# A change to a kernel

A Trainium2 kernel in raw Bass. Each change is traced through the code before it is run; then its result is given, and at the end why.

## The inputs

From the reference program:

~~~python
D_MODEL = 1024
BATCH = 1
SEQ = 1024
DEPTH = 2
CHUNK = 64
N_MIXERS = 3
HEAD_DIM = 64
ROPE_THETA = 10000.0
NORM_EPS = 1e-6
SWA_HEADS = D_MODEL // HEAD_DIM
SWA_KV_HEADS = SWA_HEADS // 8
SWA_GROUP = SWA_HEADS // SWA_KV_HEADS
SWA_WINDOW = 128
SWA_WINDOW_CHUNKS = SWA_WINDOW // CHUNK
SWA_KEYS = SWA_WINDOW_CHUNKS * CHUNK
SWA_Q_WIDTH = SWA_HEADS * HEAD_DIM
SWA_KV_WIDTH = SWA_KV_HEADS * HEAD_DIM
GMLP_BLOCK = 128
GMLP_WIDTH = 2 * D_MODEL
GMLP_GROUPS = 8
GMLP_GROUP_WIDTH = GMLP_WIDTH // GMLP_GROUPS
SB_HEADS = D_MODEL // HEAD_DIM
SB_BLOCK = 128
MLP_HIDDEN = 4 * D_MODEL
N_SWA_LAYERS = (DEPTH + N_MIXERS - 1) // N_MIXERS
N_GMLP_LAYERS = (DEPTH + N_MIXERS - 2) // N_MIXERS
N_SB_LAYERS = (DEPTH + N_MIXERS - 3) // N_MIXERS
MAX_POS_OFFSET = 4096
kernel_name = 'hybrid_chunk_causal_swa_gmlp_stickbreaking_trunk'
~~~

The reference program's inputs, by name, type and shape:

~~~text
x: float32 [1, 1024, 1024]
c: float32 [1, 1024]
positions: int32 [1, 1024]
norm1_gain: float32 [2, 1024]
norm2_gain: float32 [2, 1024]
mod_w: float32 [2, 1024, 6144]
mod_b: float32 [2, 6144]
swa_w_qkv: float32 [1, 1024, 1280]
swa_q_gain: float32 [1, 64]
swa_k_gain: float32 [1, 64]
swa_sinks: float32 [1, 16]
swa_w_o: float32 [1, 1024, 1024]
gmlp_w_uv: float32 [1, 1024, 4096]
gmlp_v_gain: float32 [1, 2048]
gmlp_w_s: float32 [1, 8, 128, 128]
gmlp_s_bias: float32 [1, 8, 128]
gmlp_w_o: float32 [1, 2048, 1024]
sb_w_qkv: float32 [0, 1024, 3072]
sb_w_o: float32 [0, 1024, 1024]
mlp_w1: float32 [2, 1024, 4096]
mlp_w2: float32 [2, 4096, 1024]
~~~

## The kernel

This version passes the check below. Parts that the changes do not touch are left out, as marked.

~~~python
import concourse.bass as bass
from concourse import mybir
from contextlib import ExitStack
D = 1024
S = 1024
P = 128
KC = D // P
HALF = 512
HEADS, KV, HD = 16, 2, 64
GROUP = HEADS // KV
CHUNK = 64
NCH = S // CHUNK
PAD = CHUNK
# ... lines 14 to 17 left out
EPS = 1e-6
MAGIC = 12582912.0
TWO_PI_1 = 6.28125
TWO_PI_2 = 0.0019350051879882812
TWO_PI_3 = 3.019915981956753e-07
# ... lines 23 to 29 stand in the diff
U_MLP = [U_WO + KC, 0]
U_GV = U_MLP[0] + MLP_UNITS
U_GU = U_GV + VCH
U_MLP[1] = U_GU + 2 * 2 * KC
UNITS = U_MLP[1] + MLP_UNITS
SKIPPED = KC * FAST
W_MLP = [U_MLP[0], U_MLP[1] + SKIPPED]
# ... lines 37 to 48 left out
def build(nc, x_in, c_in, pos_in, weights, mod_w, cols, mats, ws_in, bias_in, q_dram, v_dram, out):
# ... lines 50 to 54 left out
    with ctx:
        def sb(name, shape, dt=f32, where=ctx):
            return where.enter_context(nc.sbuf_tensor(name, shape, dt))
        def sem(name):
            return ctx.enter_context(nc.semaphore(name))
        x = sb("x", [P, KC, S])
        w_raw = sb("w_raw", [P, 2, KC, P])
        w_hi = sb("w_hi", [P, 2, KC, P], f32r)
        w_lo = sb("w_lo", [P, 2, KC, P], f32r)
        ident = sb("ident", [P, P])
# ... lines 65 to 77 left out
        h_hi = sb("h_hi", [P, KC, S], f32r)
        h_lo = sb("h_lo", [P, KC, S], f32r)
        with ExitStack() as attn:
            kf = sb("kf", [HD, KV, PAD + S], f32, attn)
            vt = sb("vt", [P, PAD + S], f32, attn)
            v_s = sb("v_s", [P, NCH, P], f32, attn)
            with ExitStack() as rope:
                cos = sb("cos", [P, S], f32, rope)
                sin = sb("sin", [P, S], f32, rope)
                qa = sb("qa", [P, 2, S], f32, rope)
                qb = sb("qb", [P, 2, S], f32, rope)
                oa = sb("oa", [P, 2, S], f32, rope)
                ob = sb("ob", [P, 2, S], f32, rope)
# ... lines 91 to 114 left out
        tmp = sb("tmp", [P, 2, S])
        mod_t = sb("mod_t", [P, 2, S])
        sumsq = mod_t[:, 1, :]
        pp = [ctx.enter_context(nc.psum_tensor(f"pp{i}", [P, S], f32)) for i in range(4)]
# ... lines 119 to 121 left out
        kgain = colt[:, o + 2:o + 3]
        qgain_a, qgain_b = qgain[:, 0:1], qgain[:, 1:2]
# ... lines 124 to 127 left out
        sel_q = colt[:, sink0 + 8:sink0 + 12]
        sel_k = colt[:, sink0 + 12:sink0 + 14]
        raw_in = [sem("raw_in0"), sem("raw_in1")]
        hi_done, lo_done = sem("hi_done"), sem("lo_done")
        gemm = sem("gemm")
        evac = [sem("evac0"), sem("evac1")]
# ... lines 134 to 138 left out
        cexp, angle, trig = sem("cexp"), sem("angle"), sem("trig")
        mt_in = [sem("mt_in0"), sem("mt_in1")]
        mt_used = sem("mt_used")
        mf_used = sem("mf_used")
        mod_mm, mod_done = sem("mod_mm"), sem("mod_done")
        sq_done, ss_done = sem("sq_done"), sem("ss_done")
        half_mm, xa_done = sem("half_mm"), sem("xa_done")
        sqa_done, ssa_done = sem("sqa_done"), sem("ssa_done")
        ss_mm, sd_done, rs_done = sem("ss_mm"), sem("sd_done"), sem("rs_done")
        rb_done, bc_done = sem("rb_done"), sem("bc_done")
# ... lines 149 to 156 stand in the diff
        sc_mm, p_max, p_exp, p_tot = sem("sc_mm"), sem("p_max"), sem("p_exp"), sem("p_tot")
        p_sum, p_norm, p_tr = sem("p_sum"), sem("p_norm"), sem("p_tr")
        p_cp = [sem("p_cp0"), sem("p_cp1")]
        vw, pv_mm, o_hi, o_lo = (sem(n) for n in ("vw", "pv_mm", "o_hi", "o_lo"))
        sinks_in, vw_zero = sem("sinks_in"), sem("vw_zero")
# ... lines 162 to 185 left out
        def columns_of(half):
            return slice(HALF * half, HALF * half + HALF)
# ... lines 188 to 192 left out
        def down_weight(w, t0, t1):
            slot = 1 if t0 < 4 else 0
# ... lines 195 to 205 left out
        def mlp_pair(layer, g, h):
            return g * 4 + (U_MLP[layer] // 2 + 2 * h)
# ... lines 208 to 213 left out
        def _(sp):
            sp.dma_start(cond[:, 0, :], c_in).then_inc(c_ld, 16)
            sp.dma_start(colt[:, :], cols).then_inc(const_in, 16)
            sp.dma_start(ones[:, :], mats[:, 1, :]).then_inc(const_in, 16)
            sp.dma_start(ident[:, :], mats[:, 0, :]).then_inc(const_in, 16)
            sp.dma_start(qa[:, 0, :].bitcast(i32), pos_in).then_inc(pos_s, 16)
            for i in range(4):
                sp.dma_start(x[:, 2 * i:2 * i + 2, :], x_in[:, 2 * i:2 * i + 2, :]).then_inc(x_ld[i], 16)
# ... lines 222 to 228 stand in the diff
                sp.dma_start(w_raw[:, s, :, :], weights[pair * 2 + (s + skip)]).then_inc(raw_in[s], 16)
            def load_down(layer, g, h, q):
                s = 1 - q % 2
                if q < 2:
                    sp.wait_ge(lo_done, mlp_pair(layer, g, h) * 2 + (4 + q))
                else:
                    sp.wait_ge(d_lo, phase(layer, g, h, 4 * DOWN_PAIRS, 4 * (q - 1) + 1))
                sp.dma_start(w_raw[:, s, :, :].rearrange("p (m c) f -> p m c f", m=2),
                             weights[bass.ds(g * 16 + (W_MLP[layer] + KC + 2 * q), 2), :, 4 * h:4 * h + 4, :]
                             .rearrange("m p c f -> p m c f")).then_inc(d_in[s], 16)
            def load_up(layer, g, h, r):
                n = 4 * h + r
                s = r % 2
                pair = g * 4 + (U_MLP[layer] // 2 + n // 2)
                if r == 2:
                    sp.wait_ge(d_lo, phase(layer, g, h, 4 * DOWN_PAIRS, 1))
                elif r == 5:
                    sp.wait_ge(d_lo, phase(layer, g, h, 4 * DOWN_PAIRS, 4 * 3 + 1))
                else:
                    sp.wait_ge(lo_done, pair * 2 + (s - 1))
                sp.dma_start(w_raw[:, s, :, :],
                             weights[g * 16 + (W_MLP[layer] + n + KC * (n // KC))]).then_inc(raw_in[s], 16)
            def load_mlp(layer):
                sp.wait_ge(lo_done, U_MLP[layer] + 1)
                with sp.Fori(0, FAST) as g:
                    for h in range(2):
                        for r in (2, 3, 4):
                            load_up(layer, g, h, r)
                        for q in range(DOWN_PAIRS):
                            load_down(layer, g, h, q)
# ... lines 259 to 292 stand in the diff
            with sp.Fori(U_MLP[0] // 2 + 4 * FAST + 1, U_MLP[1] // 2 + 1) as pair:
                for s in range(2):
                    load_block(pair, s, SKIPPED)
            load_mlp(1)
            with sp.Fori(U_MLP[1] // 2 + 4 * FAST + 1, UNITS // 2) as pair:
                for s in range(2):
                    load_block(pair, s, 2 * SKIPPED)
            for n in range(KC):
                sp.wait_ge(evac[n % 2], (UNITS - KC + n) // 2 + 1)
                sp.dma_start(out[n], x[:, n, :]).then_inc(saved, 16)
            sp.wait_ge(saved, 16 * KC)
        @block.gpsimd
        def _(pool):
            def split_lo(pair, s):
                pool.wait_ge(hi_done, pair * 2 + (s + 1))
                nc.gpsimd.tensor_tensor(out=w_lo[:, s, :, :], in0=w_raw[:, s, :, :],
                                        in1=w_hi[:, s, :, :].bitcast(f32), op=ALU.subtract).then_inc(lo_done, 1)
            nc.gpsimd.memset(kf[:, 0, 0:PAD], 0.0).then_inc(pads, 1)
            nc.gpsimd.memset(kf[:, 1, 0:PAD], 0.0).then_inc(d_lo, 1)
            nc.gpsimd.memset(vt[:, 0:PAD], 0.0).then_inc(pads, 1)
# ... lines 313 to 316 left out
            def normalise(t, b):
                pool.wait_ge(p_sum, t + 1)
                nc.gpsimd.tensor_tensor(out=pr[:, b, :, 0:P], in0=pr[:, b, :, 0:P],
                                        in1=small[:, b, 3, :].unsqueeze(2).to_broadcast([P, 4, P]),
                                        op=ALU.mult).then_inc(p_norm, 1)
# ... lines 322 to 324 left out
            def down_sums(layer, g, h, q):
# ... lines 326 to 330 left out
                nc.gpsimd.tensor_tensor(out=s1, in0=a21, in1=a22, op=ALU.add).then_inc(d_sum, 1)
                nc.gpsimd.tensor_tensor(out=s3, in0=a11, in1=a21, op=ALU.subtract).then_inc(d_sum, 1)
                pool.wait_ge(d_sum, base + 1)
                nc.gpsimd.tensor_tensor(out=s2, in0=s1, in1=a11, op=ALU.subtract).then_inc(d_sum, 1)
                pool.wait_ge(d_sum, base + 3)
                nc.gpsimd.tensor_tensor(out=s4, in0=a12, in1=s2, op=ALU.subtract).then_inc(d_sum, 1)
                pool.wait_ge(d_sum, base + 4)
            def down_low(layer, g, h, q, part):
                pool.wait_ge(d_hi, phase(layer, g, h, 4 * DOWN_PAIRS, 4 * q + part + 1))
                nc.gpsimd.tensor_tensor(out=down_target(w_lo, part), in0=down_source(part, q),
                                        in1=down_target(w_hi, part).bitcast(f32), op=ALU.subtract).then_inc(d_lo, 1)
# ... lines 342 to 365 left out
        def _(act):
            def split_hi(pair, s):
                act.wait_ge(raw_in[s], pair * 16 + 16)
                if not static(pair) or pair:
                    act.wait_ge(gemm, pair * 2 + (s - 1))
                nc.scalar.activation(w_hi[:, s, :, :], w_raw[:, s, :, :], ACT.Copy).then_inc(hi_done, 1)
            def load_mod(q, slot):
                if not static(q) or q >= 2:
                    act.wait_ge(mt_used, q - 1)
                late = 0 if static(q) and q < RING_MLP else 2 * KC
                act.dma_start(mod_t[:, slot, :], mod_w[q + (2 * KC + late)]).then_inc(mt_in[slot], 16)
            def square(k, s):
                nc.scalar.activation(tmp[:, s, :], x[:, bass.ds(k, 1), :].rearrange("p a s -> p (a s)"),
                                     ACT.Square).then_inc(sq_done, 1)
            def deviations(n, half):
                act.wait_ge(ss_mm, 2 * n + half + 1)
                nc.scalar.activation(root[:, 4 * half:4 * half + 4], pp[2][:, HALF * half:HALF * half + 4], ACT.Sqrt,
                                     bias=eps, scale=1.0 / D).then_inc(sd_done, 1)
# ... lines 384 to 390 left out
            def closing(pair, n):
                def square_half(s, half):
                    act.wait_ge(*((evac[s], pair + 1) if half else (xa_done, 2 * n - 1 + s)))
                    nc.scalar.activation(tmp[:, s, columns_of(half)], x[:, KC - 2 + s, columns_of(half)],
                                         ACT.Square).then_inc(sq_done if half else sqa_done, 1)
# ... lines 396 to 404 left out
                act.wait_ge(gemm, pair * 2 + 1)
# ... lines 406 to 409 left out
                act.wait_ge(gemm, pair * 2 + 2)
# ... lines 411 to 417 left out
                with act.Fori(0, KC // 2) as i:
# ... lines 419 to 421 left out
            nc.scalar.activation(cond[:, 1, :], cond[:, 0, :], ACT.Exp, scale=-1.0).then_inc(cexp, 1)
# ... lines 423 to 426 left out
                    act.wait_ge(ss_done, k - 1)
                square(k, k % 2)
            act.wait_ge(const_in, 48)
            for half in range(2):
                deviations(0, half)
# ... lines 432 to 500 stand in the diff
                act.wait_ge(p_max, t + 1)
                if not static(t) or t >= 4:
                    act.wait_ge(p_tr, t - 3)
                for r in range(4):
                    ins = nc.scalar.activation(pr[:, b, r, lo:], sc[:, r // 2, r % 2, lo:], ACT.Exp,
                                               bias=small[:, b, 0, r:r + 1])
                ins.then_inc(p_exp, 1)
            def probs_copy(t, n):
# ... lines 509 to 511 left out
                nc.scalar.activation(pt[:, 1, :], pp[1][:, HALF:], ACT.Copy).then_inc(p_cp[1], 1)
            def out_high(n, e):
                act.wait_ge(pv_mm, n * 2 + 2)
                nc.scalar.activation(h_hi[:, :, bass.ds(n * CHUNK, CHUNK)],
                                     pp[2][:, HALF * e:HALF * e + HALF].rearrange("p (h t) -> p h t", t=CHUNK),
                                     ACT.Copy).then_inc(o_hi, 1)
            def window(n, e):
                if not static(n) or n >= 2:
                    act.wait_ge(pv_mm, n * 2 - 2)
                nc.scalar.activation(v_w[:, e, :].rearrange("p (g c) -> p g c", g=2)[:, :, 0:HD],
                                     v_s[:, bass.ds(n, 1), :].rearrange("p a (g c) -> p (a g) c", g=KV),
                                     ACT.Copy).then_inc(vw, 1)
# ... lines 524 to 533 left out
            act.wait_ge(v_cp, 4)
# ... lines 535 to 543 left out
            def residual(pair0, first=0, count=4, split=True, squares=True):
                with act.Fori(first, first + count) as i:
                    for s in range(2):
                        if split:
                            act.wait_ge(gemm, (i + pair0) * 2 + (s + 1))
                            split_hi(i + (pair0 + 1), s)
                        if squares:
                            act.wait_ge(evac[s], i + (pair0 + 1))
# ... lines 552 to 558 left out
            def down_high(layer, g, h, q, part):
# ... lines 560 to 565 left out
                else:
                    act.wait_ge(gemm, mlp_pair(layer, g, h) * 2 + (4 if part < 2 else 5))
                nc.scalar.activation(down_target(w_hi, part), down_source(part, q), ACT.Copy).then_inc(d_hi, 1)
            def up_relu(layer, g, h, r):
                s = r % 2
                act.wait_ge(gemm, mlp_pair(layer, g, h) * 2 + (r + 1))
                src = pp[3] if r == 0 else pp[1 - s]
                nc.scalar.activation(tmp[:, s, :], src[:, :], ACT.Relu).then_inc(relu, 1)
            def quad_high(layer, g, h, i, first, last):
                nc.scalar.activation(c_hi[:, i, first:last, :], c_f[:, i, first:last, :],
                                     ACT.Copy).then_inc(c_high, 1)
# ... lines 577 to 579 left out
            def odd_high(layer, g, h, i):
                act.wait_ge(c_quad, pair_of(layer, g, h, i) * 2 + 2)
                act.wait_ge(evac[1], mlp_pair(layer, g, h) + (i + 1))
# ... lines 583 to 587 left out
            def mlp(layer):
# ... lines 589 to 594 left out
                with act.Fori(0, FAST) as g:
                    for h in range(2):
# ... lines 597 to 603 left out
                        act.wait_ge(gemm, pair * 2 + 2)
# ... lines 605 to 726 left out
        def _(dve):
            chain = [0]
            def own(ins):
                chain[0] += 1
                ins.then_inc(dv, 1)
                dve.wait_ge(dv, chain[0])
# ... lines 733 to 787 left out
            def closing(pair, n, gate):
                def residual_half(s, half):
                    dve.wait_ge(*((gemm, pair * 2 + s + 1) if half else (half_mm, 2 * n - 1 + s)))
                    xn = x[:, KC - 2 + s, columns_of(half)]
                    V.scalar_tensor_tensor(out=xn, in0=pp[s][:, columns_of(half)], scalar=mod[:, gate, KC - 2 + s:KC - 1 + s],
                                           in1=xn, op0=ALU.mult, op1=ALU.add).then_inc(evac[s] if half else xa_done, 1)
                def add_half(s, half):
# ... lines 795 to 797 left out
                    V.tensor_tensor(out=sumsq[:, columns_of(half)], in0=sumsq[:, columns_of(half)],
                                    in1=tmp[:, s, columns_of(half)], op=ALU.add).then_inc(ss_done if half else ssa_done, 1)
                def scaled(k, s, half):
                    if not static(k) or k >= 2:
                        dve.wait_ge(h_done, k + (split_count(n, half, 0) - 2))
                    V.scalar_tensor_tensor(out=tmp[:, s, columns_of(half)],
                                           in0=x[:, bass.ds(k, 1), columns_of(half)].rearrange("p a s -> p (a s)"),
                                           scalar=amp[:, n, bass.ds(k, 1)], in1=pp[2][:, columns_of(half)],
                                           op0=ALU.mult, op1=ALU.mult).then_inc(t_done, 1)
                def low(k, s, half):
                    dve.wait_ge(nh_done, k + split_count(n, half, 0))
                    h_k = h_hi[:, bass.ds(k, 1), columns_of(half)].rearrange("p a s -> p (a s)")
                    V.scalar_tensor_tensor(out=h_lo[:, bass.ds(k, 1), columns_of(half)].rearrange("p a s -> p (a s)"),
                                           in0=tmp[:, s, columns_of(half)], scalar=mod[:, 3 * n, bass.ds(k, 1)],
                                           in1=h_k.bitcast(f32), op0=ALU.add, op1=ALU.subtract).then_inc(h_done, 1)
# ... lines 813 to 853 left out
            for part in range(2):
                acc = mod_acc[:, :] if part == 0 else tmp[:, 0, :]
                for k in range(KC):
# ... lines 857 to 860 left out
                    if k == 0:
                        V.tensor_scalar(acc, mod_first[:, q, :], cond[:, 2, 0:1], None, ALU.mult).then_inc(mf_used, 1)
                    else:
                        V.scalar_tensor_tensor(out=acc, in0=mod_first[:, q, :], scalar=cond[:, 2, k:k + 1],
                                               in1=acc, op0=ALU.mult, op1=ALU.add).then_inc(mf_used, 1)
# ... lines 866 to 868 left out
            for part in range(2):
                dve.wait_ge(mod_mm, part + 1)
                V.tensor_reduce(out=col_sum[:, :], in_=pp[3][:, :].rearrange("p (k c) -> p k c", c=P), axis=X,
                                op=ALU.add).then_inc(col_summed, 1)
                dve.wait_ge(col_summed, part + 1)
                V.tensor_tensor(out=mod[:, part, :], in0=col_sum[:, :], in1=mod_b(part), op=ALU.add).then_inc(mod_done, 1)
# ... lines 875 to 877 left out
            own(V.tensor_scalar(sin[:, :], cos[:, :], inv_freq, None, ALU.mult))
            own(V.tensor_scalar(cos[:, :], sin[:, :], 1.0 / TWO_PI, MAGIC, ALU.mult, ALU.add))
            own(V.tensor_scalar(cos[:, :], cos[:, :], MAGIC, None, ALU.subtract))
            for part in (TWO_PI_1, TWO_PI_2, TWO_PI_3):
                own(V.scalar_tensor_tensor(out=sin[:, :], in0=cos[:, :], scalar=-part, in1=sin[:, :],
                                           op0=ALU.mult, op1=ALU.add))
            own(V.tensor_scalar(sin[:, :], sin[:, :], -PI, PI, ALU.max, ALU.min))
            own(V.scalar_tensor_tensor(out=cos[:, :], in0=sin[:, :], scalar=-1.0, in1=sin[:, :],
                                       op0=ALU.mult, op1=ALU.max))
            V.tensor_scalar(cos[:, :], cos[:, :], -1.0, PI / 2, ALU.mult, ALU.add).then_inc(angle, 1)
            mod_q = [0]
            def mods(count):
                for _ in range(count):
# ... lines 891 to 936 stand in the diff
                if not static(t) or t >= 4:
                    dve.wait_ge(p_norm, t - 3)
                V.tensor_reduce(out=small[:, b, 2, :], in_=pr[:, b, :, :], axis=X, op=ALU.add).then_inc(p_tot, 1)
                dve.wait_ge(p_tot, t + 1)
                V.reciprocal(small[:, b, 3, :], small[:, b, 2, :]).then_inc(p_sum, 1)
            def maxima(t, b):
                lo = PAD if static(t) and t < 2 else 0
# ... lines 944 to 949 left out
            def probs_copy(t, n):
# ... lines 951 to 953 left out
                V.tensor_copy(pt[:, 0, :], pp[1][:, 0:HALF]).then_inc(p_cp[0], 1)
            def out_low(n, e):
                cs = bass.ds(n * CHUNK, CHUNK)
                dve.wait_ge(o_hi, n + 1)
                V.tensor_tensor(out=h_lo[:, :, cs],
                                in0=pp[2][:, HALF * e:HALF * e + HALF].rearrange("p (h t) -> p h t", t=CHUNK),
                                in1=h_hi[:, :, cs].bitcast(f32), op=ALU.subtract).then_inc(o_lo, 1)
# ... lines 961 to 968 left out
                if b % 2 and (not static(t) or t >= 5):
                    out_low(m * 2 + ((b - 1) // 2 - 2), ((b - 1) // 2) % 2)
            dve.wait_ge(evac[0], U_WO // 2)
            dve.wait_ge(v_cp, 4)
            for g in range(KV):
# ... lines 974 to 980 stand in the diff
                for b in range(4):
                    step(m, b)
            with dve.Fori(2, NCH // 2 - 1) as m:
                for b in range(4):
                    step(m, b)
            for b in range(8):
                step(NCH // 2 - 1, b)
            def residual(pair0, n0, gate, first=0, count=4, late=None, zeroed=None, squares=True):
                with dve.Fori(first, first + count) as i:
                    for s in range(2):
# ... lines 991 to 997 left out
                        dve.wait_ge(gemm, (i + pair0) * 2 + (s + 1))
                        V.scalar_tensor_tensor(out=xn, in0=pp[s][:, :], scalar=mod[:, gate, bass.ds(i * 2 + s, 1)],
                                               in1=xn, op0=ALU.mult, op1=ALU.add).then_inc(evac[s], 1)
# ... lines 1001 to 1010 left out
            def quad(layer, g, h, r, half, out, counter):
                s = r % 2
                src = pp[3] if r == 0 else pp[1 - s]
                V.scalar_tensor_tensor(out=out, in0=src[:, columns_of(half)], scalar=0.0, in1=tmp[:, s, columns_of(half)],
                                       op0=ALU.max, op1=ALU.mult).then_inc(counter, 1)
            def f32_of(i, c):
                return c_f[:, i, c, :]
            def diff(i, out, a, b):
                V.tensor_tensor(out=f32_of(i, out), in0=a, in1=b, op=ALU.subtract).then_inc(c_diff, 1)
            def quad_low(layer, g, h, i, event, first, last):
                dve.wait_ge(c_high, pair_of(layer, g, h, i) * 4 + event)
                V.tensor_tensor(out=c_lo[:, i, first:last, :], in0=c_f[:, i, first:last, :],
                                in1=c_hi[:, i, first:last, :].bitcast(f32), op=ALU.subtract).then_inc(c_low, 1)
            def even_unit(layer, g, h, i):
# ... lines 1025 to 1029 left out
                dve.wait_ge(evac[0], mlp_pair(layer, g, h) + (i + 1))
# ... lines 1031 to 1033 left out
            def odd_unit(layer, g, h, i):
# ... lines 1035 to 1038 left out
                dve.wait_ge(evac[1], mlp_pair(layer, g, h) + (i + 1))
# ... lines 1040 to 1049 left out
            def down_evacuate(layer, g, h, q):
                banks = (pp[q % 2][:, 0:HALF], pp[q % 2][:, HALF:], pp[2][:, columns_of(q % 2)])
                for t in range(PRODUCTS):
# ... lines 1053 to 1057 left out
                    V.scalar_tensor_tensor(out=xn, in0=banks[BANK[t]], scalar=mod[:, 6 * layer + GATE2, 2 * q + m:2 * q + m + 1],
                                           in1=xn, op0=ALU.mult, op1=ALU.add).then_inc(d_ev, 1)
            def mlp(layer):
# ... lines 1061 to 1078 left out
                def up(i, s, tile):
# ... lines 1080 to 1083 left out
                    V.scalar_tensor_tensor(out=tmp[:, s, :], in0=tile[:, :], scalar=0.0, in1=tmp[:, s, :],
                                           op0=ALU.max, op1=ALU.mult).then_inc(evac[s], 1)
# ... lines 1086 to 1165 left out
        def _(pe):
            T = nc.tensor
            def ready(pair, s):
                pe.wait_ge(lo_done, pair * 2 + (s + 1))
                if not static(pair) or pair:
                    pe.wait_ge(evac[s], pair)
# ... lines 1172 to 1180 left out
            def unit(pair, s, hi, lo, chunk_ready=None, hooks=None, tile=None):
                ready(pair, s)
                for k in range(KC):
                    if chunk_ready:
                        pe.wait_ge(chunk_ready[0], chunk_ready[1] + k)
                    last = products(s, k, hi, lo, tile=tile)
                    if hooks and k in hooks:
                        hooks[k]()
                last.then_inc(gemm, 1)
            def normed_pair(pair):
                ready(pair, 0)
                ready(pair, 1)
                for k in range(KC + LAG):
                    if k < KC:
                        pe.wait_ge(h_done, k + 1)
                        last = products(0, k, h_hi, h_lo)
                        if k == KC - 1:
                            last.then_inc(gemm, 1)
                    if k >= LAG:
                        last = products(1, k - LAG, h_hi, h_lo)
                last.then_inc(gemm, 1)
            def closing_pair(pair, hi, lo, n, columns=None):
                for half in range(2):
                    for s in range(2):
# ... lines 1205 to 1214 left out
                        last.then_inc(gemm if half else half_mm, 1)
            def opening_pair(pair, n, tiles=(None, None)):
# ... lines 1217 to 1220 left out
                for half in range(2):
                    for k in range(KC + LAG):
                        if half == 0 and k == LAG:
                            ready(pair, 1)
                            if tiles[1] is not None:
                                pe.wait_ge(evac[0], pair)
                        if k < KC:
                            pe.wait_ge(h_done, split_count(n, half, k))
                            last = products(0, k, h_hi, h_lo, (half,), tiles[0])
                            if half and k == KC - 1:
                                last.then_inc(gemm, 1)
# ... lines 1232 to 1237 left out
                last.then_inc(gemm, 1)
            def mod_columns(part, counter, count, acc=None, tile=None):
                pe.wait_ge(counter, count)
                if part is not None:
                    pe.wait_ge(mod_done, part)
                acc = mod_acc[:, :] if acc is None else acc
                for k in range(KC):
                    last = T.transpose((pp[3] if tile is None else tile)[:, P * k:P * k + P], acc[:, P * k:P * k + P],
                                       ident[:, :])
                last.then_inc(mod_mm, 1)
            def token_sums(heads, select, counter):
                for b in range(KC):
                    last = T.matmul(pp[2][:, heads * b:heads * b + heads], tmp[:, 0, P * b:P * b + P], select,
                                    start=True, stop=True)
                last.then_inc(counter, 1)
# ... lines 1253 to 1256 left out
            def token_squares(n, half):
                pe.wait_ge(*((ss_done, squares(n)) if half or not n else (ssa_done, 2 * n)))
                for b in range(4):
                    last = T.matmul(pp[2][:, HALF * half + b:HALF * half + b + 1],
                                    sumsq[:, HALF * half + P * b:HALF * half + P * b + P], ones[:, 0:1],
                                    start=True, stop=True)
                last.then_inc(ss_mm, 1)
            def spread_norm(n, half):
                pe.wait_ge(rb_done, 2 * n + half + 1)
                for b in range(4 * half, 4 * half + 4):
                    last = T.transpose(pp[2][:, P * b:P * b + P], mod_t[:, 0, P * b:P * b + P], ident[:, :])
                last.then_inc(bc_done, 1)
            pe.wait_ge(const_in, 48)
            for half in range(2):
                token_squares(0, half)
            mod_columns(0, mf_used, KC)
# ... lines 1273 to 1309 stand in the diff
                    pe.wait_ge(p_exp, t - 1)
                for r in range(4):
                    last = T.matmul(score_tile(g)[:, r // 2, r % 2, 0:P], qf[:, g, P * r:P * r + P],
                                    kf[:, g, bass.ds(n * CHUNK, P)], start=True, stop=True)
                last.then_inc(sc_mm, 1)
            def turn(t, n, b):
                g = b % 2
                pe.wait_ge(p_norm, t + 1)
                if not static(n) or n:
                    pe.wait_ge(p_cp[g], n)
                for r in range(4):
                    last = T.transpose(pp[1][:, HALF * g + P * r:HALF * g + P * r + P], pr[:, b, r, 0:P], ident[:, :])
                last.then_inc(p_tr, 1)
            def mix(n, g, e):
# ... lines 1324 to 1328 left out
                T.matmul(pp[2][:, HALF * e:HALF * e + HALF], v_w[:, e, P * g:P * g + P], pt[:, g, :],
                         start=g == 0, stop=g == 1).then_inc(pv_mm, 1)
            def step(m, b):
                t = m * 4 + b
                if not static(t) or t + 1 < 2 * NCH:
                    scores(t + 1, m * 2 + (b + 1) // 2, (b + 1) % 2)
                if not static(t) or 3 <= t < 2 * NCH + 3:
                    mix(m * 2 + ((b + 1) // 2 - 2), (b + 1) % 2, ((b + 1) // 2) % 2)
                if not static(t) or 2 <= t < 2 * NCH + 2:
                    turn(t - 2, m * 2 + (b // 2 - 1), (b + 2) % 4)
# ... lines 1339 to 1345 stand in the diff
                    step(m, b)
            with pe.Fori(2, NCH // 2 - 1) as m:
                for b in range(4):
                    step(m, b)
            for b in range(7):
                step(NCH // 2 - 1, b)
            pe.wait_ge(o_lo, NCH)
            for late in range(2):
                with pe.Fori(U_WO // 2 + 2 * late, U_WO // 2 + 2 * late + 1) as pair:
                    for s in range(2):
                        unit(pair, s, h_hi, h_lo)
                if late == 0:
                    unit(U_WO // 2 + 1, 0, h_hi, h_lo)
                    unit(U_WO // 2 + 1, 1, h_hi, h_lo, hooks={5: lambda: mod_columns(4, mf_used, 3 * KC)})
            closing_pair(U_WO // 2 + 3, h_hi, h_lo, 1, lambda: mod_columns(5, mf_used, 4 * KC))
# ... lines 1361 to 1375 left out
            def down_products(layer, g, h, q):
                banks = (pp[q % 2][:, 0:HALF], pp[q % 2][:, HALF:], pp[2][:, columns_of(q % 2)])
                for t in range(PRODUCTS):
# ... lines 1379 to 1383 left out
                    if t == 0 and q < 2:
                        pe.wait_ge(evac[1 - q], mlp_pair(layer, g, h) + 2)
# ... lines 1386 to 1391 left out
                    for i in range(2):
                        slot, k = (1, 2 * t + i) if t < 4 else (0, 2 * (t - 4) + i)
# ... lines 1394 to 1398 left out
            def mlp(layer):
# ... lines 1400 to 1404 left out
                with pe.Fori(0, FAST) as g:
                    for h in range(2):
# ... lines 1407 to 1409 left out
                        unit(pair + 2, 0, h_hi, h_lo, tile=pp[3],
                             hooks={5: lambda: gate_columns(g)} if h and layer == 0 else None)
# ... lines 1412 to 1421 left out
            def v_turn(c, s, pair):
                pe.wait_ge(evac[s], pair + 1)
# ... lines 1424 to 1454 left out
            for kb in range(2):
# ... lines 1456 to 1460 left out
                with pe.Fori(1, 4) as i:
                    for s in range(2):
                        unit(kb * KC + i + U_GU // 2, s, h_hi, h_lo,
                             hooks={4: lambda: blend(kb * KC + i * 2 + (s - 1), 1 - s, kb, i + (s - 1))})
                hid_units(kb * KC + (U_GU // 2 + 4), kb * KC + HID_G, close=3 if kb else None,
                          hooks={2: lambda: blend(kb * KC + 7, 1, kb, 3)})
            mlp(1)
def kernel(x, c, positions, norm1_gain, norm2_gain, mod_w, mod_b, swa_w_qkv, swa_q_gain, swa_k_gain,
# ... lines 1469 to 1498 left out
    kgain = np.concatenate([f["kg"][0][:HD // 2]] * 2 + [f["kg"][0][HD // 2:]] * 2)
# ... lines 1500 to 1528 left out
~~~

## The check

Each version is built for the chip and then run in the instruction-level simulator with its race detector on. The run must end, and the outputs must be finite and agree with the reference within bounds. A version can fail by a data race, a semaphore race, a deadlock, NaN or inf, wrong values, a read of memory that it has not written, or a refusal by the build. The simulator fills memory that was never written with NaN and refuses most reads of bytes that still belong to an earlier tile. The race detector takes semaphore waits and drains, with what follows from them, as order. Queue order serves between TensorE's matmuls and transposes, except in the row-tile case below; on another engine it does not order a compute instruction's write after an earlier compute instruction's read, whatever the distance. It also counts as data races, when nothing orders them, two engines on one PSUM bank and 32-partition quadrant, reads included; two matmuls from different row tiles of one tiling mode into one bank and quadrant; and two Pool instructions in which different Q7 cores both read or both write the same 16 partitions, the cores being counted from each operand's start partition. A wait on an engine's compute instruction covers its earlier compute instructions. Most reads of SBUF or PSUM bytes last written under another tensor's name are refused, padding included.

## Change 1, to the kernel above

~~~diff
--- before.py
+++ after.py
@@ -23,7 +23,7 @@
 PI = 3.1415925
 TWO_PI = 6.283185307179586
 LAG = 3
-U_Q, U_K, U_V = 0, KC, KC + 1
+U_K, U_Q, U_V = 0, 1, KC + 1
 U_WO = KC + 2
 FAST = MLP_GROUPS - 1
 MLP_UNITS = KC * FAST + 2 * KC
@@ -149,8 +149,9 @@
         t_done, nh_done, h_done = sem("t_done"), sem("nh_done"), sem("h_done")
         q_sq, q_sum, q_ss, q_sd = sem("q_sq"), sem("q_sum"), sem("q_ss"), sem("q_sd")
         q_rc, q_rb, q_bc, q_cs = sem("q_rc"), sem("q_rb"), sem("q_bc"), sem("q_cs")
-        k_normed, k_swap, k_roped, kf_in = sem("k_normed"), sem("k_swap"), sem("k_roped"), sem("kf_in")
-        q_roped, q_out = sem("q_roped"), sem("q_out")
+        k_swap, k_roped, kf_in = sem("k_swap"), sem("k_roped"), sem("kf_in")
+        q_turned = sem("q_turned")
+        q_out = [sem(f"q_out{j}") for j in range(4)]
         pads = sem("pads")
         v_tr, v_cp = sem("v_tr"), sem("v_cp")
         qf_in = [sem("qf_in0"), sem("qf_in1")]
@@ -222,7 +223,7 @@
             for q in range(2 * KC):
                 if q == KC:
                     for s in range(2):
-                        sp.dma_start(w_raw[:, s, :, :], weights[s]).then_inc(raw_in[s], 16)
+                        sp.dma_start(w_raw[:, s, :, :], weights[(KC, 0)[s]]).then_inc(raw_in[s], 16)
                 sp.dma_start(mod_first[:, q, :], mod_w[q]).then_inc(mf_in[q], 16)
             def load_block(pair, s, skip=0):
                 sp.wait_ge(lo_done, pair * 2 + (s - 1))
@@ -259,34 +260,36 @@
                         load_up(layer, g, h, 5)
                 sp.wait_ge(d_lo, phase(layer, FAST, 0, 4 * DOWN_PAIRS, 1))
             def save_q(j):
-                sp.wait_ge(q_roped, j + 1)
+                sp.wait_ge(q_cs, 2 * j + 2)
                 for i in range(4):
                     head = 4 * (j % 2) + i
                     for part, src in ((0, oa), (1, ob)):
                         sp.dma_start(q_dram[:, j // 2, 32 * part:32 * part + 32, head, :].rearrange("n d t -> d n t"),
-                                     src[32 * i:32 * i + 32, j % 2, :].rearrange("d (n t) -> d n t", t=CHUNK)).then_inc(q_out, 16)
-            with sp.Fori(1, 3) as pair:
+                                     src[32 * i:32 * i + 32, 1 - j % 2, :].rearrange("d (n t) -> d n t", t=CHUNK)).then_inc(q_out[j], 16)
+            with sp.Fori(1, 4) as pair:
                 for s in range(2):
-                    load_block(pair, s)
-            for j in range(3):
-                save_q(j)
-                for s in range(2):
-                    load_block(3 + j, s)
-            load_block(6, 0)
+                    load_block(pair, s, -1)
+            save_q(0)
+            load_block(4, 0, -1)
+            load_block(4, 1)
+            save_q(1)
+            for s in range(2):
+                load_block(5, s)
+            save_q(2)
             save_q(3)
-            load_block(6, 1)
             def load_q(t, n, g):
                 if not static(t) or t >= 2:
                     sp.wait_ge(sc_mm, t - 1)
                 sp.dma_start(qf[:, g, :], q_dram[n, g]).then_inc(qf_in[g], 16)
-            sp.wait_ge(q_out, 16 * 8 * 4)
+            for j in range(4):
+                sp.wait_ge(q_out[j], 16 * 8)
             sp.wait_ge(k_roped, 2)
             for g in range(KV):
                 load_q(g, 0, g)
             with sp.Fori(1, NCH) as n:
                 for g in range(KV):
                     load_q(n * 2 + g, n, g)
-            with sp.Fori(7, U_MLP[0] // 2 + 1) as pair:
+            with sp.Fori(6, U_MLP[0] // 2 + 1) as pair:
                 for s in range(2):
                     load_block(pair, s)
             load_mlp(0)
@@ -432,69 +435,70 @@
             split_hi(0, 0)
             split_hi(0, 1)
             norm(0)
-            def head_roots(j, heads):
-                act.wait_ge(q_ss, j + 1)
+            def head_roots(c, heads):
+                act.wait_ge(q_ss, c + 1)
                 nc.scalar.activation(root[:, 0:heads * KC], pp[2][:, 0:heads * KC], ACT.Sqrt,
                                      bias=eps, scale=1.0 / HD).then_inc(q_sd, 1)
-                act.wait_ge(q_rc, j + 1)
+                act.wait_ge(q_rc, c + 1)
                 spread = tmp[:, 1, :].rearrange("p (b r h d) -> p b r h d", b=KC, h=heads, d=HD // 2)
                 for r in range(4 // heads):
                     ins = nc.scalar.activation(spread[:, :, r, :, :],
                                                inv[:, 0:heads * KC].rearrange("p (b h) -> p b h", h=heads)
                                                .unsqueeze(3).to_broadcast([P, KC, heads, HD // 2]), ACT.Copy)
                 ins.then_inc(q_rb, 1)
+            def first_half(j):
+                act.wait_ge(gemm, U_Q + 2 * j + 1)
+                if j >= 2:
+                    act.wait_ge(q_turned, j - 1)
+                nc.scalar.activation(qa[:, 1 - j % 2, :], pp[1][:, :], ACT.Copy).then_inc(evac[1], 1)
+                split_hi(j + 1, 1)
+                act.wait_ge(evac[1], j + 1)
+                nc.scalar.activation(tmp[:, 0, :], qa[:, 1 - j % 2, :], ACT.Square).then_inc(q_sq, 1)
             load_mod(0, 0)
             load_mod(1, 1)
-            for j in range(4):
-                slot = j % 2
-                act.wait_ge(gemm, 2 * j + 1)
-                split_hi(j + 1, 0)
-                if j >= 2:
-                    act.wait_ge(q_roped, j - 1)
-                nc.scalar.activation(qa[:, slot, :], pp[0][:, :], ACT.Copy).then_inc(evac[0], 1)
-                if j:
-                    load_mod(4 * j, 0)
-                load_mod(4 * j + 2, 0) if j == 0 else load_mod(4 * j + 1, 1)
-                act.wait_ge(gemm, 2 * j + 2)
-                split_hi(j + 1, 1)
-                nc.scalar.activation(qb[:, slot, :], pp[1][:, :], ACT.Copy).then_inc(evac[1], 1)
-                if j:
-                    act.wait_ge(q_roped, j)
-                act.wait_ge(evac[0], j + 1)
-                nc.scalar.activation(tmp[:, 0, :], qa[:, slot, :], ACT.Square).then_inc(q_sq, 1)
-                act.wait_ge(evac[1], j + 1)
-                nc.scalar.activation(tmp[:, 1, :], qb[:, slot, :], ACT.Square).then_inc(q_sq, 1)
-                load_mod(4 * j + 3, 1) if j == 0 else load_mod(4 * j + 2, 0)
-                if j == 0:
-                    act.wait_ge(angle, 1)
-                    nc.scalar.activation(cos[:, :], cos[:, :], ACT.Sin).then_inc(trig, 1)
-                    nc.scalar.activation(sin[:, :], sin[:, :], ACT.Sin).then_inc(trig, 1)
-                head_roots(j, 4)
-                if j:
-                    load_mod(4 * j + 3, 1)
             act.wait_ge(gemm, U_K + 1)
-            act.wait_ge(q_roped, 3)
-            nc.scalar.activation(qa[:, 0, :], pp[0][:, :], ACT.Copy).then_inc(evac[0], 1)
-            act.wait_ge(q_roped, 4)
-            act.wait_ge(evac[0], U_K // 2 + 1)
-            nc.scalar.activation(tmp[:, 0, :], qa[:, 0, :], ACT.Square).then_inc(q_sq, 1)
-            split_hi(5, 0)
-            head_roots(4, KV)
-            act.wait_ge(k_normed, 1)
+            nc.scalar.activation(tmp[:, 0, :], pp[0][:, :], ACT.Square).then_inc(q_sq, 1)
+            nc.scalar.activation(qa[:, 0, :], pp[0][:, :], ACT.Copy, scale=kgain).then_inc(evac[0], 1)
+            split_hi(1, 0)
+            act.wait_ge(evac[0], 1)
             act.dma_start(qb[0:64, 0, :], qa[64:128, 0, :]).then_inc(k_swap, 16)
             act.dma_start(qb[64:128, 0, :], qa[0:64, 0, :]).then_inc(k_swap, 16)
+            act.wait_ge(angle, 1)
+            nc.scalar.activation(cos[:, :], cos[:, :], ACT.Sin).then_inc(trig, 1)
+            nc.scalar.activation(sin[:, :], sin[:, :], ACT.Sin).then_inc(trig, 1)
+            head_roots(0, KV)
+            load_mod(2, 0)
+            load_mod(3, 1)
+            first_half(0)
+            for j in range(4):
+                slot = 1 - j % 2
+                act.wait_ge(gemm, U_Q + 2 * j + 2)
+                nc.scalar.activation(qb[:, slot, :], pp[0][:, :], ACT.Copy).then_inc(evac[0], 1)
+                act.wait_ge(q_bc, j + 1)
+                act.wait_ge(evac[0], j + 2)
+                nc.scalar.activation(tmp[:, 1, :], qb[:, slot, :], ACT.Square).then_inc(q_sq, 1)
+                split_hi(j + 2, 0)
+                if j == 0:
+                    act.wait_ge(k_roped, 2)
+                    for g in range(KV):
+                        for part in range(2):
+                            act.dma_start(kf[32 * part:32 * part + 32, g, PAD:],
+                                          oa[64 * part + 32 * g:64 * part + 32 * g + 32, 0, :]).then_inc(kf_in, 16)
+                if j < 3:
+                    load_mod(4 * j + 4, 0)
+                    load_mod(4 * j + 5, 1)
+                head_roots(j + 1, 4)
+                if j < 3:
+                    load_mod(4 * j + 6, 0)
+                    load_mod(4 * j + 7, 1)
+                    first_half(j + 1)
             act.wait_ge(gemm, U_V + 1)
             nc.scalar.activation(vt[:, PAD:], pp[1][:, :], ACT.Copy).then_inc(evac[1], 1)
             split_hi(5, 1)
             for j in range(4):
                 act.wait_ge(v_tr, j + 1)
                 nc.scalar.activation(v_s[:, 4 * j:4 * j + 4, :],
-                                     pp[3][:, 0:HALF].rearrange("p (n c) -> p n c", n=4), ACT.Copy).then_inc(v_cp, 1)
-            act.wait_ge(k_roped, 2)
-            for g in range(KV):
-                for part in range(2):
-                    act.dma_start(kf[32 * part:32 * part + 32, g, PAD:],
-                                  oa[64 * part + 32 * g:64 * part + 32 * g + 32, 0, :]).then_inc(kf_in, 16)
+                                     pp[1][:, columns_of(j % 2)].rearrange("p (n c) -> p n c", n=4), ACT.Copy).then_inc(v_cp, 1)
             def exps(t, b):
                 lo = PAD if static(t) and t < 2 else 0
                 sc = score_tile(b % 2)
@@ -891,46 +895,46 @@
                     q = mod_q[0]
                     mod_step(q, q % KC, q % 2, q // 2 + 1)
                     mod_q[0] += 1
-            def head_reciprocals(j, heads):
-                dve.wait_ge(q_sd, j + 1)
+            def head_reciprocals(c, heads):
+                dve.wait_ge(q_sd, c + 1)
                 V.reciprocal(inv[:, 0:heads * KC], root[:, 0:heads * KC]).then_inc(q_rc, 1)
-                dve.wait_ge(q_bc, j + 1)
+            head_reciprocals(0, KV)
+            mods(2)
+            dve.wait_ge(trig, 2)
+            dve.wait_ge(k_swap, 32)
+            own(V.tensor_tensor(out=oa[:, 0, :], in0=qa[:, 0, :], in1=cos[:, :], op=ALU.mult))
+            own(V.tensor_tensor(out=qb[:, 0, :], in0=qb[:, 0, :], in1=sin[:, :], op=ALU.mult))
+            for r, op in ((slice(0, 64), ALU.subtract), (slice(64, 128), ALU.add)):
+                own(V.tensor_tensor(out=oa[r, 0, :], in0=oa[r, 0, :], in1=qb[r, 0, :], op=op))
+            dve.wait_ge(q_bc, 1)
+            V.tensor_tensor(out=oa[:, 0, :], in0=oa[:, 0, :], in1=pp[2][:, :], op=ALU.mult).then_inc(k_roped, 2)
+            mods(2)
             for j in range(4):
-                slot = j % 2
-                if j == 2:
+                slot = 1 - j % 2
+                a, b, c, d = (t[:, slot, :] for t in (qa, qb, oa, ob))
+                def turn(out, src, gain, by):
+                    own(V.scalar_tensor_tensor(out=out, in0=src, scalar=gain, in1=by, op0=ALU.mult, op1=ALU.mult))
+                dve.wait_ge(q_sq, 2 * j + 3)
+                V.tensor_tensor(out=tmp[:, 0, :], in0=tmp[:, 0, :], in1=tmp[:, 1, :], op=ALU.add).then_inc(q_sum, 1)
+                if j:
+                    dve.wait_ge(*((kf_in, 16 * 4) if j == 1 else (q_out[j - 2], 16 * 8)))
+                turn(c, a, qgain_a, cos[:, :])
+                turn(d, b, qgain_b, sin[:, :])
+                own(V.tensor_tensor(out=c, in0=c, in1=d, op=ALU.subtract))
+                head_reciprocals(j + 1, 4)
+                turn(d, b, qgain_b, cos[:, :])
+                turn(a, a, qgain_a, sin[:, :])
+                V.tensor_tensor(out=d, in0=d, in1=a, op=ALU.add).then_inc(q_turned, 1)
+                if j == 1:
                     mod_part(2)
-                mods(2)
-                dve.wait_ge(q_sq, 2 * (j + 1))
-                V.tensor_tensor(out=tmp[:, 0, :], in0=tmp[:, 0, :], in1=tmp[:, 1, :], op=ALU.add).then_inc(q_sum, 1)
-                mods(1)
-                head_reciprocals(j, 4)
-                if j == 0:
-                    dve.wait_ge(trig, 2)
-                V.tensor_tensor(out=tmp[:, 0, :], in0=cos[:, :], in1=pp[2][:, :], op=ALU.mult).then_inc(q_cs, 1)
-                V.tensor_tensor(out=tmp[:, 1, :], in0=sin[:, :], in1=pp[2][:, :], op=ALU.mult).then_inc(q_cs, 1)
-                dve.wait_ge(q_cs, 2 * j + 2)
-                if j >= 2:
-                    dve.wait_ge(q_out, 16 * 8 * (j - 1))
-                def turn(dst, src, gain, by):
-                    own(V.scalar_tensor_tensor(out=dst[:, slot, :], in0=src[:, slot, :], scalar=gain, in1=tmp[:, by, :],
-                                               op0=ALU.mult, op1=ALU.mult))
-                turn(oa, qa, qgain_a, 0)
-                turn(ob, qb, qgain_b, 1)
-                own(V.tensor_tensor(out=oa[:, slot, :], in0=oa[:, slot, :], in1=ob[:, slot, :], op=ALU.subtract))
-                turn(qb, qb, qgain_b, 0)
-                turn(qa, qa, qgain_a, 1)
-                V.tensor_tensor(out=ob[:, slot, :], in0=qb[:, slot, :], in1=qa[:, slot, :], op=ALU.add).then_inc(q_roped, 1)
-                mods(1)
-            head_reciprocals(4, KV)
-            V.scalar_tensor_tensor(out=qa[:, 0, :], in0=qa[:, 0, :], scalar=kgain, in1=pp[2][:, :],
-                                   op0=ALU.mult, op1=ALU.mult).then_inc(k_normed, 1)
-            dve.wait_ge(k_normed, 1)
-            own(V.tensor_tensor(out=tmp[:, 0, :], in0=qa[:, 0, :], in1=cos[:, :], op=ALU.mult))
-            dve.wait_ge(q_out, 16 * 8 * 3)
-            dve.wait_ge(k_swap, 32)
-            own(V.tensor_tensor(out=tmp[:, 1, :], in0=qb[:, 0, :], in1=sin[:, :], op=ALU.mult))
-            for r, op in ((slice(0, 64), ALU.subtract), (slice(64, 128), ALU.add)):
-                V.tensor_tensor(out=oa[r, 0, :], in0=tmp[r, 0, :], in1=tmp[r, 1, :], op=op).then_inc(k_roped, 1)
+                if j < 3:
+                    mods(2)
+                dve.wait_ge(q_turned, j + 1)
+                dve.wait_ge(q_bc, j + 2)
+                V.tensor_tensor(out=c, in0=c, in1=pp[2][:, :], op=ALU.mult).then_inc(q_cs, 1)
+                V.tensor_tensor(out=d, in0=d, in1=pp[2][:, :], op=ALU.mult).then_inc(q_cs, 1)
+                if j < 3:
+                    mods(2)
             mod_part(3)
             def sums(t, b):
                 dve.wait_ge(p_exp, t + 1)
@@ -974,7 +978,8 @@
                 V.tensor_copy(score_tile(g)[:, :, :, P:P + 1],
                               colt[:, sink0 + 4 * g:sink0 + 4 * g + 4].rearrange("p (a b k) -> p a b k", a=2, b=2)).then_inc(sinks_in, 1)
             dve.wait_ge(sinks_in, 2)
-            dve.wait_ge(q_out, 16 * 8 * 4)
+            for j in range(4):
+                dve.wait_ge(q_out[j], 16 * 8)
             dve.wait_ge(kf_in, 16 * 4)
             V.memset(v_w[:, :, :], 0.0).then_inc(vw_zero, 1)
             for m in range(2):
@@ -1273,37 +1278,43 @@
             for half in range(2):
                 spread_norm(0, half)
             mod_columns(1, mf_used, 2 * KC, tmp[:, 0, :])
-            def head_squares(j):
-                if j == 4:
-                    pe.wait_ge(q_sq, 9)
+            def head_squares(c):
+                if c == 0:
+                    pe.wait_ge(q_sq, 1)
                 else:
-                    pe.wait_ge(q_sum, j + 1)
-                if j:
-                    pe.wait_ge(q_cs, 2 * j)
-                token_sums(*((KV, sel_k) if j == 4 else (4, sel_q)), q_ss)
-            def head_spread(j):
-                pe.wait_ge(q_rb, j + 1)
+                    pe.wait_ge(q_sum, c)
+                if c == 1:
+                    pe.wait_ge(k_roped, 2)
+                elif c:
+                    pe.wait_ge(q_cs, 2 * (c - 1))
+                token_sums(*((4, sel_q) if c else (KV, sel_k)), q_ss)
+            def head_spread(c):
+                pe.wait_ge(q_rb, c + 1)
                 spread(q_bc)
             normed_pair(0)
+            unit(1, 0, h_hi, h_lo, hooks={3: lambda: head_squares(0)})
+            unit(1, 1, h_hi, h_lo, hooks={1: lambda: head_spread(0), 4: lambda: head_squares(1)})
             for j in range(3):
-                unit(1 + j, 0, h_hi, h_lo, hooks={3: lambda: head_squares(j), 6: lambda: head_spread(j)})
-                unit(1 + j, 1, h_hi, h_lo)
-                if j == 1:
-                    mod_columns(2, mt_used, KC)
-            unit(4, 0, h_hi, h_lo, hooks={3: lambda: head_squares(3), 6: lambda: head_spread(3)})
-            unit(4, 1, h_hi, h_lo, hooks={4: lambda: head_squares(4), 7: lambda: head_spread(4)})
+                unit(2 + j, 0, h_hi, h_lo, hooks={2: lambda: head_spread(j + 1)})
+                hooks = {4: lambda: head_squares(j + 2)}
+                if j == 0:
+                    hooks[2] = lambda: mod_columns(2, mt_used, KC)
+                if j == 2:
+                    hooks[2] = lambda: mod_columns(3, mt_used, 2 * KC)
+                unit(2 + j, 1, h_hi, h_lo, hooks=hooks)
+            head_spread(4)
             pe.wait_ge(evac[1], U_V // 2 + 1)
             pe.wait_ge(pads, 2)
             pe.wait_ge(d_lo, 1)
             for j in range(4):
-                if j:
-                    pe.wait_ge(v_cp, j)
+                if j >= 2:
+                    pe.wait_ge(v_cp, j - 1)
                 for r in range(4):
                     n = 4 * j + r
-                    last = T.transpose(pp[3][:, P * r:P * r + P], vt[:, CHUNK * n:CHUNK * n + P], ident[:, :])
+                    last = T.transpose(pp[1][:, HALF * (j % 2) + P * r:HALF * (j % 2) + P * r + P],
+                                       vt[:, CHUNK * n:CHUNK * n + P], ident[:, :])
                 last.then_inc(v_tr, 1)
             pe.wait_ge(v_cp, 4)
-            mod_columns(3, mt_used, 2 * KC)
             def scores(t, n, g):
                 pe.wait_ge(qf_in[g], n * 16 + 16)
                 if not static(t) or t >= 2:
@@ -1339,7 +1350,6 @@
             pe.wait_ge(kf_in, 16 * 4)
             pe.wait_ge(sinks_in, 2)
             pe.wait_ge(evac[1], U_WO // 2)
-            pe.wait_ge(q_cs, 8)
             scores(0, 0, 0)
             for m in range(2):
                 for b in range(4):
~~~

### Trace

1. The hunks, in order.
- Constants: K is unit 0, Q units 1 to 8, V unit 9; `U_WO` stays 10.
- Semaphores: `k_normed` and `q_roped` go, `q_turned` comes, `q_out` becomes a list of four.
- SP: the first weights are `weights[(KC, 0)[s]]`; `save_q` waits on `q_cs` and reads slot `1 - j % 2`; loads are resequenced.
- ACT: K comes first (Square, then Copy with `scale=kgain`, swap DMAs), then Q halves from `pp[1]` and `pp[0]`; `kf` DMAs move early; V copies read `pp[1]`.
- DVE: RoPE comes before the norm factor in `pp[2]`; `mods` are respaced.
- DVE sinks: four `q_out` waits.
- PE: sums, spreads and mod transposes move to other hooks; V transposes use `pp[1]`; the `q_cs, 8` wait before `scores` goes.

2. Weight order. Pair 0 loads blocks 8 (K) and 0. With skip -1, pairs 1 to 3 load 1,2; 3,4; 5,6. Pair 4 loads 7, then 9 (V) with skip 0. That matches units 0 to 9. Pair 5 loads 10 and 11, and the later loop begins at 6. `raw_in[0]` reaches 96 with pair 5, the value `split_hi(5, 0)` wants. The ACT splits stay in the order (1,0),(1,1),(2,0),…,(5,1), as Pool's `hi_done` counts need. Host packing is left out.

3. Does ACT's earlier Square into `tmp[:, 0, :]` race with norm 0? It waits for `gemm` 1. PE reaches that only after `h_done` 8, so `low` has finished with both tmp slots, and `mod_columns(1, …, tmp[:, 0, :])` precedes on PE. No race. The following Copy carries `evac[0]` 1 and so covers the Square's read of `pp[0]` before unit 2 writes it. The scale is a [P,1] fp32 column, which ACTIVATE takes as a per-partition pointer; `const_in` 48 was waited earlier on ACT.

4. K arithmetic. Squares are taken from raw `pp[0]`, the gain enters `qa`, and the rotation is linear. The spread puts head h at partitions 64r+32h+d, so both halves of a head get the same factor and multiplying afterwards by `pp[2]` is equivalent. The swap DMAs wait for `evac[0]` 1, DVE for `k_swap` 32, and every DVE step of K's rotation before the multiply goes through `own`. The multiply does `then_inc(k_roped, 2)`. The Trainium skill's overview (Key Constraints) gives compute semaphores an increment of 1, against 16 for DMA. Is 2 refused? The visible waits want exactly 2 and one instruction supplies it; the skill describes no refusal, and nothing printed settles the builder's answer. This stays a small risk.

5. Start-up cycle check. Unit 2 hook 3 needs `q_sq` 1, from ACT after `gemm` 1. `q_ss` 1 lets ACT do `head_roots(0)`, DVE gives `q_rc` 1 and then steps 0 and 1, giving `mt_used` 2. `load_mod(2)` and `load_mod(3)` want 1 and 2. Then `first_half(0)` gives `evac[1]` 1 and the split for unit 3. Unit 3 hook 1 spreads K (`q_bc` 1); ACT then squares b0 (`q_sq` 3), DVE gives `k_roped` 2 and `q_sum` 1, and hook 4 needs exactly those. It advances.

6. Middle trip j=1. ACT takes `gemm` 5, writes `qb[:, 0, :]`, waits `q_bc` 2 from unit 4 hook 2, and gives `q_sq` 5. DVE gives `q_sum` 2 and waits `kf_in` 64, issued by ACT in j=0. Unit 5 hook 2 wants `mt_used` 8: steps 6 and 7 follow `q_bc` 2 and their loads precede `first_half(1)`. Hook 4 wants `q_sum` 2 and `q_cs` 2, both from before. `mod_part(2)` comes after steps 0 to 7 and before step 8 restarts `mod_acc`. Met on all three engines.

7. Last trips. j=2 waits `q_out[0]` 128; SP reaches `save_q(0)` after loading pair 3. Steps total 4+4+4+4 = 16, so unit 9 hook 2 gets `mt_used` 16 after `q_bc` 4 from unit 8, and `mod_done` 3. Hook 4 wants `q_sum` 4 and `q_cs` 6. `head_roots(4)` gives `q_rb` 5 and the final spread runs. Pair 5 is loaded after `save_q(1)`, whose `q_cs` 4 needs only unit 6, so `split_hi(5, 0)` cannot be starved.

8. Buffer reuse.
- `qa[:, 0, :]` and `qb[:, 0, :]` are rewritten at j=1 with no `q_turned` wait; ACT's earlier `act.wait_ge(k_roped, 2)` covers K's reads and the swaps. For j≥2, `q_turned, j - 1` covers slot j-2.
- `oa` slot 0 against the `kf` DMAs: `kf_in` 64 at j=1. Slots at j=2 and 3: `q_out[0]` and `q_out[1]` at 128, all eight DMAs of each.
- `tmp[:, 0, :]` is rewritten after `q_ss`; `tmp[:, 1, :]` after `act.wait_ge(q_bc, j + 1)`. The spread's write of slot 1 comes after `q_ss`, behind DVE's addition.
- `inv`: DVE has `q_bc, j+1` before the next reciprocal; `root`: ACT has waited for `q_rc`.

9. PSUM. `pp[2]` sums c=1 wait `k_roped` 2; later ones wait `q_cs` 2(c-1), both multiplies of the previous spread. Spreads follow `q_rb`, which covers the Sqrt's read. V transposes start after `evac[1]` 5 (four Q halves and V). j=0 and 1 use different banks of `pp[1]`; j=2 waits `v_cp` 1 and j=3 waits `v_cp` 2. The PSUM page lets different banks be used at once, so ACT reading one and PE writing the other is clean. `v_cp` 4 precedes `turn`'s writes.

10. Was the removed `pe.wait_ge(q_cs, 8)` needed? `mix` writes `pp[2]`. PE still waits `sinks_in` 2, and the sink copies follow the final multiplies and `mod_part(3)` on DVE; a wait on them covers those. `mod_part(3)`'s read of `pp[3]` is likewise ahead. The `score_tile` definition is left out, but either way these waits stand before `scores`.

11. The Q arithmetic: c = a·ga·cos − b·gb·sin is kept by `own` before d is reused; d = b·gb·cos + a·ga·sin ends in `q_turned`, waited before scaling. The factor is common to both halves of a head. Equal up to rounding.

12. Memory reused after `rope`: SP waits all four `q_out` and `k_roped`, and `q_cs` 8 inside `save_q(3)`. The `kf` DMAs' reads of `oa` are now implied through DVE's j=1 wait. DVE waits the same before `v_w`. Hidden Pool lines that might lean on the earlier-firing `k_roped` cannot be judged.

13. Weighing. No fault follows from the printed lines. The riskiest new access is the overwrite of `qa[:, 0, :]` by Q's second group without a `q_turned` wait, closed by `act.wait_ge(k_roped, 2)`. What remains is the increment of 2 and unseen lines. The forecast is a pass.

Verdict before the run: it passes the check (chance of passing: 83 in 100).

### Result

The version passed the check. It also gave the right result on a Trainium2 chip.

## Why change 1 passed

A near version failed with a semaphore race:

~~~text
SemaphoreRace: DVE (I-3947) waits for semaphore $166 q_out >= 128, which can be met by SP (I-103) (incremented it to 16), SP (I-104) (incremented it to 32), SP (I-105) (incremented it to 48), SP (I-106) (incremented it to 64), SP (I-107) (incremented it to 80), SP (I-108) (incremented it to 96), SP (I-109) (incremented it to 112), SP (I-110) (incremented it to 128) and also by SP (I-109) (incremented it to 112), SP (I-110) (incremented it to 128), SP (I-116) (incremented it to 144), SP (I-117) (incremented it to 160), SP (I-118) (incremented it to 176), SP (I-119) (incremented it to 192), SP (I-120) (incremented it to 208), SP (I-121) (incremented it to 224): on hardware the wait may pass af [cut]
~~~

From that version to this one (the hunks that bear on the fault; 2 others are left out):

~~~diff
--- before.py
+++ after.py
@@ -151,5 +151,6 @@
         q_rc, q_rb, q_bc, q_cs = sem("q_rc"), sem("q_rb"), sem("q_bc"), sem("q_cs")
         k_swap, k_roped, kf_in = sem("k_swap"), sem("k_roped"), sem("kf_in")
-        q_roped, q_out, q_turned = sem("q_roped"), sem("q_out"), sem("q_turned")
+        q_turned = sem("q_turned")
+        q_out = [sem(f"q_out{j}") for j in range(4)]
         pads = sem("pads")
         v_tr, v_cp = sem("v_tr"), sem("v_cp")
@@ -265,5 +266,5 @@
                     for part, src in ((0, oa), (1, ob)):
                         sp.dma_start(q_dram[:, j // 2, 32 * part:32 * part + 32, head, :].rearrange("n d t -> d n t"),
-                                     src[32 * i:32 * i + 32, 1 - j % 2, :].rearrange("d (n t) -> d n t", t=CHUNK)).then_inc(q_out, 16)
+                                     src[32 * i:32 * i + 32, 1 - j % 2, :].rearrange("d (n t) -> d n t", t=CHUNK)).then_inc(q_out[j], 16)
             with sp.Fori(1, 4) as pair:
                 for s in range(2):
@@ -915,5 +917,6 @@
                 dve.wait_ge(q_sq, 2 * j + 3)
                 V.tensor_tensor(out=tmp[:, 0, :], in0=tmp[:, 0, :], in1=tmp[:, 1, :], op=ALU.add).then_inc(q_sum, 1)
-                dve.wait_ge(*((kf_in, 16 * 4) if j == 1 else (q_out, 16 * 8 * max(j - 1, 0))))
+                if j:
+                    dve.wait_ge(*((kf_in, 16 * 4) if j == 1 else (q_out[j - 2], 16 * 8)))
                 turn(c, a, qgain_a, cos[:, :])
                 turn(d, b, qgain_b, sin[:, :])
~~~

The weakest place is DVE's reuse of the `oa` and `ob` slots. At j=2 `slot = 1 - j % 2` is 1, the slot whose eight `save_q(0)` DMAs may still be reading. The line `dve.wait_ge(*((kf_in, 16 * 4) if j == 1 else (q_out[j - 2], 16 * 8)))` waits for 128 on `q_out[0]`, a semaphore that only those eight DMAs raise, by 16 each. Nothing less than all of them meets it.

The near version had one `q_out` for all groups. The message says that its wait for 128 can be met by I-103 to I-110, and also by I-109, I-110 and I-116 to I-121. That second set is two DMAs of one group and six of the next, again 8 × 16 = 128, with I-103 to I-108 unfinished. `save_q(1)` waits for `q_cs` 4, not for the first group's completion. The DMA page gives the rule: one semaphore per in-flight slot, not one per stream, because increments of a later DMA can fill the count while an earlier one is unfinished. The message, as far as it is printed, reports the wait and not an overwrite of `oa`.

The kernel before the change also waited on one `q_out`, by `dve.wait_ge(q_out, 16 * 8 * (j - 1))`, and passed. What protected it is not traced here. SP's and DVE's final waits for 512 on one semaphore needed every DMA and were sound.

The trace in hindsight. The forecast was right. Step 8 decided it: `q_out[0]` and `q_out[1]` at 128, "all eight DMAs of each", is the very point on which the near version failed, though the trace did not name the mixing of two groups on one counter. The result settles step 4's doubt: the build takes `then_inc(k_roped, 2)` on a compute instruction, and it also ran correctly on the chip, although the overview page states an increment of 1 for compute. Step 12 left hidden Pool lines open; the pass shows no fault there. Step 10 rested partly on the left-out `score_tile` and reasoned for both cases.

To carry over. Where a wait must mean that one group of DMAs has finished and a later group can be in flight on the same semaphore, check whether increments of the later group can make up the count; a separate semaphore per group removes that, while a wait for the total of all groups does not need it.
